# Two transformer blocks: gated recurrence, convolution, feed-forward, then attention branches

A Trainium2 kernel in Tile, and a series of changes to it. Each change is traced through the code, then its result is given.

The kernel handles 256 tokens of width 2048 as two tiles of 128 tokens, and splits activations and weights into high and low F32R parts whose products TensorE sums in PSUM banks. `proj` leaves tokens on partitions and 512 weight columns along the bank, while `proj_t` leaves weight columns on partitions and the tokens of both parts along the bank. The first block runs a bidirectional gated recurrence, a short convolution and a gated feed-forward; the second runs a 31-tap convolution, causal attention with forget gates and attention over a memory. ScalarE and VectorE evacuate the banks, all weight matrices but the forget gates' eight columns arrive through `split` from rotating pools, and the framework derives the semaphores from the tiles that each instruction reads and writes.

## The inputs

The reference program's inputs, by name, type and shape:

~~~text
x: float32 [1, 256, 2048]
attn_norm_w: float32 [1, 2048]
w_in: float32 [1, 2048, 8192]
lb_fwd: float32 [1, 1024]
lb_bwd: float32 [1, 1024]
hgrn_norm_w: float32 [1, 1024]
conv_w: float32 [1, 3, 1024]
w_out: float32 [1, 2048, 2048]
ffn_norm_w: float32 [1, 2048]
w_gate_up: float32 [1, 2048, 11264]
w_down: float32 [1, 5632, 2048]
final_norm_w: float32 [2048]
mem_2: float32 [1, 256, 2048]
norm_g_2: float32 [1, 2048]
mem_norm_g_2: float32 [1, 2048]
w_in_2: float32 [1, 2048, 6664]
b_f_2: float32 [1, 8]
conv_w_2: float32 [1, 31, 512]
conv_b_2: float32 [1, 512]
conv_ln_g_2: float32 [1, 512]
conv_ln_b_2: float32 [1, 512]
w_conv_pw_2: float32 [1, 512, 512]
w_mem_kv_2: float32 [1, 2048, 1024]
w_out_2: float32 [1, 2048, 2048]
final_g_2: float32 [2048]
~~~

## The kernel

This version passes the check below.

~~~python
from contextlib import ExitStack
import concourse.bass as bass
import concourse.tile as tile
from concourse import mybir
from concourse.masks import make_identity
from concourse._compat import with_exitstack
F32 = mybir.dt.float32
F32R = mybir.dt.float32r
I32 = mybir.dt.int32
U8 = mybir.dt.uint8
AF = mybir.ActivationFunctionType
ALU = mybir.AluOpType
AX = mybir.AxisListType
PSUM = bass.MemoryType.PSUM
D = 2048
T = 256
NT = 2
CW = 512
KT = 16
DFF = 5632
EPS = 1e-6
NEG = -3.0e38
EXPLN = "natural_log_exp_and_others"
@with_exitstack
def tile_two_blocks(
    ctx, tc, x, attn_norm_w, w_in, lb_fwd, lb_bwd, hgrn_norm_w, conv_w, w_out, ffn_norm_w,
    w_gate_up, w_down, final_norm_w, mem_2, norm_g_2, mem_norm_g_2, w_in_2, b_f_2, conv_w_2,
    conv_b_2, conv_ln_g_2, conv_ln_b_2, w_conv_pw_2, w_mem_kv_2, w_out_2, final_g_2, out,
):
    nc = tc.nc
    x, mem, out = x[0], mem_2[0], out[0]
    w_in, w_out, w_gate_up, w_down = w_in[0], w_out[0], w_gate_up[0], w_down[0]
    w_in2, w_pw, w_kv, w_out2 = w_in_2[0], w_conv_pw_2[0], w_mem_kv_2[0], w_out_2[0]
    const = ctx.enter_context(tc.tile_pool(name="const", bufs=1))
    small = ctx.enter_context(tc.tile_pool(name="small", bufs=3))
    wraw = ctx.enter_context(tc.tile_pool(name="wraw", bufs=4))
    wsp = ctx.enter_context(tc.tile_pool(name="wsp", bufs=4))
    upool = ctx.enter_context(tc.tile_pool(name="upool", bufs=8))
    dram = ctx.enter_context(tc.tile_pool(name="dram", bufs=1, space=bass.MemoryType.DRAM))
    lowp = ctx.enter_context(tc.tile_pool(name="lowp", bufs=2))
    pmm = ctx.enter_context(tc.tile_pool(name="pmm", bufs=5, space=PSUM))
    phd = ctx.enter_context(tc.tile_pool(name="phd", bufs=3, space=PSUM))
    def stt(out, in0, scalar, in1, op0, op1):
        nc.vector.scalar_tensor_tensor(out=out, in0=in0, scalar=scalar, in1=in1, op0=op0, op1=op1)
    def tt(out, a, b, op):
        nc.vector.tensor_tensor(out=out, in0=a, in1=b, op=op)
    def ts(out, a, s1, op0, s2=None, op1=None):
        if op1 is None:
            nc.vector.tensor_scalar(out=out, in0=a, scalar1=s1, scalar2=None, op0=op0)
        else:
            nc.vector.tensor_scalar(out=out, in0=a, scalar1=s1, scalar2=s2, op0=op0, op1=op1)
    def act(out, in_, func=AF.Copy, **kw):
        nc.scalar.activation(out=out, in_=in_, func=func, **kw)
    def cols(src, c, n=CW):
        return src[:, c * n:(c + 1) * n].rearrange("(t p) d -> p t d", p=128)
    def bank(shape):
        return phd.tile(shape, F32, tag="h", name="h")
    def rep(a, n):
        return a.unsqueeze(1).to_broadcast([128, n, a.shape[-1]])
    def new_unit():
        return upool.tile([128, 4, 2, T], F32R, tag="u", name="u")
    def transposed(src, j):
        ps = bank([128, 2, T])
        for a in range(2):
            for t in range(NT):
                nc.tensor.transpose(
                    out=ps[:, a, t * 128:(t + 1) * 128], in_=src(t, 2 * j + a), identity=ident
                )
        return ps
    def unit_from(src, scale):
        u = new_unit()
        for j in range(2):
            ps = transposed(src, j)
            for a in range(2):
                k = 2 * j + a
                act(u[:, k, 0], ps[:, a], scale=scale(k))
                stt(u[:, k, 1], ps[:, a], scale(k), u[:, k, 0].bitcast(F32), ALU.mult, ALU.subtract)
        return u
    def unit_split(u, src, k0, n):
        hi = u[:, k0:k0 + n, 0]
        act(hi, src)
        tt(u[:, k0:k0 + n, 1], src, hi.bitcast(F32), ALU.subtract)
    more_raw = []
    def split(w, r0, nk, c0, n, pool=wsp):
        with tc.high_priority(4000):
            raw = (more_raw[-1] if more_raw else wraw).tile([128, nk, n], F32, tag="raw", name="raw")
            more_raw.reverse()
            nc.sync.dma_start(
                out=raw, in_=w[r0:r0 + nk * 128, c0:c0 + n].rearrange("(k p) n -> p k n", p=128)
            )
            wh = pool.tile([128, nk, n], F32R, tag="wh", name="wh")
            wl = pool.tile([128, nk, n], F32R, tag="wl", name="wl")
            act(wh, raw)
            tt(wl, raw, wh.bitcast(F32), ALU.subtract)
        return wh, wl
    def mm_bank():
        return pmm.tile([128, CW], F32, tag="p", name="p")
    def proj(units, w, c0, first_nk=2, after=None):
        pt = [mm_bank() for t in range(NT)]
        last = len(units) - 1
        for i, (u, r0) in enumerate(units):
            if callable(u):
                u = u()
            nk = first_nk if i == 0 else 2
            for k0 in range(0, 4, nk):
                wh, wl = split(w, r0 + k0 * 128, nk, c0, CW)
                for a in range(nk):
                    k = k0 + a
                    for t in range(NT):
                        sl = slice(t * 128, (t + 1) * 128)
                        st, sp = i == 0 and k == 0, i == last and k == 3
                        nc.tensor.matmul(pt[t], lhsT=u[:, k, 0, sl], rhs=wh[:, a], start=st, stop=False)
                        nc.tensor.matmul(pt[t], lhsT=u[:, k, 0, sl], rhs=wl[:, a], start=False, stop=False)
                        nc.tensor.matmul(pt[t], lhsT=u[:, k, 1, sl], rhs=wh[:, a], start=False, stop=sp)
            if after is not None:
                after(i)
        return pt
    def proj_t(units, w, c0, dst):
        pt = [mm_bank() for f in range(4)]
        last = len(units) - 1
        for i, (u, r0) in enumerate(units):
            for k0 in (0, 2):
                wh, wl = split(w, r0 + k0 * 128, 2, c0, CW)
                for f in range(4):
                    fs = slice(f * 128, (f + 1) * 128)
                    for a in range(2):
                        k = k0 + a
                        st, sp = i == 0 and k == 0, i == last and k == 3
                        both = u[:, k].rearrange("p a t -> p (a t)")
                        if sp:
                            nc.tensor.matmul(pt[f][:, :T], lhsT=wl[:, a, fs], rhs=u[:, k, 0], start=False, stop=False)
                            nc.tensor.matmul(pt[f], lhsT=wh[:, a, fs], rhs=both, start=False, stop=True)
                        else:
                            nc.tensor.matmul(pt[f], lhsT=wh[:, a, fs], rhs=both, start=st, stop=False)
                            nc.tensor.matmul(pt[f][:, :T], lhsT=wl[:, a, fs], rhs=u[:, k, 0], start=False, stop=False)
        with tc.high_priority(4000):
            for f in range(4):
                low = lowp.tile([128, T], F32, tag="low", name="low")
                act(low, pt[f][:, T:])
                tt(dst[:, f], pt[f][:, :T], low, ALU.add)
    def dense(units):
        return [(u, 512 * i) for i, u in enumerate(units)]
    def new_stats():
        return small.tile([128, NT, 4, 6], F32, tag="bst", name="bst")
    def stats_piece(st, src, c):
        for t in range(NT):
            nc.vector.bn_stats(out=st[:, t, c], in_=src(t))
    def inv_root(dst, ms, n):
        ts(ms, ms, EPS, ALU.add)
        nc.gpsimd.tensor_tensor(out=dst, in0=ms, in1=mhalf[:, :n], op=ALU.pow)
    def mean_square(mv, n):
        ms = small.tile([128, n], F32, tag="ms", name="ms")
        tt(ms, mv[:, :, 0], mv[:, :, 0], ALU.mult)
        tt(ms, ms, mv[:, :, 1], ALU.add)
        return ms
    def rstd_of(st, name):
        mv = small.tile([128, NT, 2], F32, tag="mv", name="mv")
        for t in range(NT):
            nc.vector.bn_aggr(out=mv[:, t], in_=st[:, t])
        r = const.tile([128, NT], F32, name=name)
        inv_root(r, mean_square(mv, NT), NT)
        return r
    def along_free(r, pool, name):
        ps = bank([128, T])
        for t in range(NT):
            nc.tensor.matmul(
                ps[:, t * 128:(t + 1) * 128], lhsT=r[:, t:t + 1].to_broadcast([128, 128]), rhs=ident,
                start=True, stop=True,
            )
        b = pool.tile([128, T], F32, name=name, bufs=1)
        nc.vector.tensor_copy(out=b, in_=ps)
        return b
    ident = const.tile([128, 128], F32, name="ident")
    make_identity(nc, ident)
    mhalf = const.tile([128, 4], F32, name="mhalf")
    nc.vector.memset(mhalf, -0.5)
    vectors = [
        ("mng", mem_norm_g_2[0], 16), ("attn", attn_norm_w[0], 16), ("lbf", lb_fwd[0], 8),
        ("lbb", lb_bwd[0], 8), ("hnw", hgrn_norm_w[0], 8), ("ffn", ffn_norm_w[0], 16),
        ("fin", final_norm_w, 16), ("ng", norm_g_2[0], 16), ("cvb", conv_b_2[0], 4),
        ("lng", conv_ln_g_2[0], 4), ("lnb", conv_ln_b_2[0], 4),
    ]
    off, nv = {}, 0
    for name, _, n in vectors:
        off[name] = nv
        nv += n
    cm = const.tile([128, nv], F32, name="cm")
    cw3 = const.tile([128, 24], F32, name="cw3")
    cw31 = const.tile([128, 124], F32, name="cw31")
    vm = const.tile([16, 128], F32, name="vm")
    nc.scalar.dma_start(out=vm, in_=vectors[0][1].rearrange("(a b) -> a b", b=128))
    def rows_to_columns(dst, src, n):
        ps = bank([128, n])
        nc.tensor.transpose(out=ps, in_=src, identity=ident[:n, :n])
        nc.vector.tensor_copy(out=dst, in_=ps)
    def col(name, k):
        o = off[name] + k
        return cm[:, o:o + 1]
    cmm = const.tile([128, 16], F32, name="cmm")
    hg = ExitStack()
    hp1 = hg.enter_context(tc.tile_pool(name="hp1", bufs=1))
    hp2 = hg.enter_context(tc.tile_pool(name="hp2", bufs=2))
    mk_d = dram.tile([128, 4, T], F32, name="mk_d")
    mv_d = dram.tile([128, NT, CW], F32, name="mv_d")
    st_m = new_stats()
    mp = []
    def load_mem(c):
        p = hp1.tile([128, NT, CW], F32, tag=("sc0", "sc1")[c % 2], name="mp")
        with tc.high_priority(4000):
            nc.sync.dma_start(out=p, in_=cols(mem, c))
        mp.append(p)
    warm = hp1.tile([128, 128], F32, tag="t0", name="warm")
    nc.vector.memset(warm, 0.0)
    wps = bank([128, 128])
    for i in range(6):
        nc.tensor.matmul(wps, lhsT=warm, rhs=warm, start=True, stop=True)
    load_mem(0)
    rows_to_columns(cmm, vm, 16)
    mu = []
    def mem_unit(c):
        def build():
            p = mp[c]
            u = unit_from(
                lambda t, k: p[:, t, k * 128:(k + 1) * 128], lambda k: cmm[:, 4 * c + k:4 * c + k + 1]
            )
            mu.append(u)
            return u
        return build
    st = new_stats()
    xp = []
    def load_x(c):
        p = hp1.tile([128, NT, CW], F32, tag=("sc0", "sc1", "ff", "fb")[c], name="xp")
        with tc.high_priority(4000):
            nc.sync.dma_start(out=p, in_=cols(x, c))
        xp.append(p)
    def ahead(i):
        if i < 3:
            load_mem(i + 1)
        else:
            load_x(0)
    pt_k = proj([(mem_unit(c), 512 * c) for c in range(4)], w_kv, 0, 1, ahead)
    for c in range(4):
        stats_piece(st_m, lambda t: mp[c][:, t], c)
    rsm = rstd_of(st_m, "rsm")
    with tc.tile_pool(name="rows", bufs=1) as rows:
        vb = rows.tile([nv, 128], F32, name="vb")
        for name, src, n in vectors:
            nc.gpsimd.dma_start(
                out=vb[off[name]:off[name] + n], in_=src.rearrange("(a b) -> a b", b=128)
            )
        v3 = rows.tile([24, 128], F32, name="v3")
        nc.gpsimd.dma_start(out=v3, in_=conv_w[0].rearrange("t (c p) -> (t c) p", p=128))
        v31 = rows.tile([124, 128], F32, name="v31")
        nc.gpsimd.dma_start(out=v31, in_=conv_w_2[0].rearrange("t (c p) -> (t c) p", p=128))
        rows_to_columns(cm, vb, nv)
        rows_to_columns(cw3, v3, 24)
        rows_to_columns(cw31, v31, 124)
    wfg = const.tile([128, 16], F32, name="wfg")
    tt(wfg, cm[:, off["fin"]:off["fin"] + 16], cm[:, off["ng"]:off["ng"] + 16], ALU.mult)
    lb = const.tile([128, 16], F32, name="lb")
    onem = const.tile([128, 16], F32, name="onem")
    lsum = small.tile([128, 16], F32, tag="lsum", name="lsum", bufs=1)
    lbp = cm[:, off["lbf"]:off["lbf"] + 16]
    tt(lb, lbp, lbp, ALU.subtract)
    act(lb, lb, AF.Exp)
    nc.vector.reciprocal(out=lsum, in_=lb)
    tt(lb, lb, lsum, ALU.mult)
    tt(lb, lb, lb, ALU.subtract)
    ts(onem, lb, -1.0, ALU.mult, 1.0, ALU.add)
    masks = hp1.tile([128, 5, 128], U8, name="masks")
    with tc.tile_pool(name="mk", bufs=1) as mkp:
        ia = mkp.tile([128, 128], I32, name="ia")
        ib = mkp.tile([128, 128], I32, name="ib")
        nc.gpsimd.iota(ia, pattern=[[0, 128]], base=0, channel_multiplier=1)
        nc.gpsimd.iota(ib, pattern=[[1, 128]], base=0, channel_multiplier=0)
        tt(ia, ia, ib, ALU.bitwise_xor)
        for l in range(5):
            ts(ib, ia, l, ALU.logical_shift_right)
            ts(masks[:, l], ib, 1, ALU.is_equal)
    cums = const.tile([128, T], F32, name="cums")
    nc.gpsimd.memset(cums, 1.0)
    nc.gpsimd.affine_select(
        out=cums[:, :128], in_=cums[:, :128], pattern=[[1, 128]], compare_op=ALU.is_ge, fill=0.0,
        base=0, channel_multiplier=-1,
    )
    cmask = const.tile([128, 128], F32, name="cmask")
    nc.gpsimd.memset(cmask, 0.0)
    nc.gpsimd.affine_select(
        out=cmask, in_=cmask, pattern=[[-1, 128]], compare_op=ALU.is_ge, fill=NEG,
        base=0, channel_multiplier=1,
    )
    bfb = const.tile([128, 8], F32, name="bfb")
    nc.gpsimd.dma_start(out=bfb, in_=b_f_2[0].partition_broadcast(128))
    def evac(pt, dst, scale, func=AF.Copy):
        for t in range(NT):
            if scale is None:
                act(dst[:, t], pt[t], func)
            else:
                act(dst[:, t], pt[t], func, scale=scale[:, t:t + 1])
    def head_src(tok):
        return lambda t, k: tok[:, t, k * 128:(k + 1) * 128]
    def arr(tag, pool=None):
        return (pool or hp1).tile([128, 4, T], F32, tag=tag, name=tag)
    tok = arr("z", hp2).rearrange("p (t a) b -> p t (a b)", t=NT)
    evac(pt_k, tok, rsm)
    mkT = arr("y")
    for j in range(2):
        act(mkT[:, 2 * j:2 * j + 2], transposed(head_src(tok), j))
    nc.scalar.dma_start(out=mk_d, in_=mkT)
    pt_v = proj(dense(mu), w_kv, 512, 2, lambda i: load_x(i + 1) if i < 3 else None)
    with tc.high_priority(4000):
        for c in range(4):
            stats_piece(st, lambda t: xp[c][:, t], c)
        rs0 = rstd_of(st, "rs0")
        xu = []
        for c in range(4):
            for t in range(NT):
                ts(xp[c][:, t], xp[c][:, t], rs0[:, t:t + 1], ALU.mult)
            xu.append(unit_from(head_src(xp[c]), lambda k, c=c: col("attn", 4 * c + k)))
    mvt = arr("z", hp2).rearrange("p (t a) b -> p t (a b)", t=NT)
    evac(pt_v, mvt, rsm)
    nc.scalar.dma_start(out=mv_d, in_=mvt)
    win = dense(xu)
    def flat(a):
        return a.rearrange("p h t -> p (h t)")
    def v3w(a, w):
        return flat(a).rearrange("p (m two w) -> p m two w", two=2, w=w)
    def products(k, q, s, t):
        ps = bank([128, 4, 128])
        for h in range(4):
            nc.tensor.matmul(
                ps[:, h], lhsT=k[:, h, s * 128:(s + 1) * 128], rhs=q[:, h, t * 128:(t + 1) * 128],
                start=True, stop=True,
            )
        return ps
    def gates(d, hf, q, f, k, qf):
        z = arr("z", hp2)
        proj_t(win, w_in, 1024 * (1 + d) + 512 * hf, z)
        act(f, z, AF.Sigmoid)
        act(k, z, AF.Sigmoid, scale=-1.0)
        for h in range(4):
            o = 8 * d + 4 * hf + h
            ts(f[:, h], f[:, h], onem[:, o:o + 1], ALU.mult, lb[:, o:o + 1], ALU.add)
            ts(k[:, h], k[:, h], onem[:, o:o + 1], ALU.mult)
        tt(qf, q, f, ALU.mult)
    def recurrence_scores(q, fs, kf, kb, qf, qb):
        sc = [arr(f"sc{s}") for s in range(NT)]
        kt = arr("kt", hp2)
        tt(kt, kf, kb, ALU.add)
        for s in range(NT):
            ps = products(kt, q, s, s)
            act(sc[s][:, :, s * 128:(s + 1) * 128], ps)
        tot = [flat(f) for f in fs]
        spare = [hp1.tile([128, 2 * T], F32, tag=f"t{d}", name=f"t{d}") for d in range(2)]
        for l in range(7):
            w = 1 << l
            m = 4 * T // (2 * w)
            kt, qt = arr("kt", hp2), arr("qt", hp2)
            act(v3w(kt, w)[:, :, 0], v3w(kf, w)[:, :, 0])
            act(v3w(kt, w)[:, :, 1], v3w(kb, w)[:, :, 1])
            act(v3w(qt, w)[:, :, 0], v3w(qb, w)[:, :, 0])
            act(v3w(qt, w)[:, :, 1], v3w(qf, w)[:, :, 1])
            for s in range(NT):
                ps = products(kt, qt, s, s)
                dst = sc[s][:, :, s * 128:(s + 1) * 128]
                if l < 5:
                    nc.vector.copy_predicated(
                        out=dst, mask=masks[:, l:l + 1].to_broadcast([128, 4, 128]), data=ps
                    )
                else:
                    for b in range(0, 128, w):
                        o = b + w if (b // w) % 2 == 0 else b - w
                        act(dst[b:b + w, :, o:o + w], ps[b:b + w, :, o:o + w])
            tf, tb = (a[:, :2 * m].rearrange("p (m two) -> p m two", two=2) for a in tot)
            bc = [128, m, w]
            def scale(a, half, by, other):
                a = v3w(a, w)[:, :, half]
                tt(a, a, by[:, :, other:other + 1].to_broadcast(bc), ALU.mult)
            scale(kf, 0, tf, 1)
            scale(qf, 1, tf, 0)
            scale(kb, 1, tb, 0)
            scale(qb, 0, tb, 1)
            if l < 6:
                for d, a in enumerate((tf, tb)):
                    tt(spare[d][:, :m].unsqueeze(2), a[:, :, 0:1], a[:, :, 1:2], ALU.mult)
                tot, spare = spare, tot
        act(sc[0][:, :, 128:], products(kf, qf, 0, 1))
        act(sc[1][:, :, :128], products(kb, qb, 1, 0))
        return sc
    mixed = {}
    for hf in range(2):
        z = arr("z", hp2)
        q = arr("q")
        proj_t(win, w_in, 512 * hf, z)
        act(q, z, AF.Sigmoid)
        tt(q, q, z, ALU.mult)
        fs = [arr("ff"), arr("fb")]
        ks = [arr("kf"), arr("kb")]
        qs = [arr("qf"), arr("qb")]
        for d in range(2):
            gates(d, hf, q, fs[d], ks[d], qs[d])
        sc = recurrence_scores(q, fs, ks[0], ks[1], qs[0], qs[1])
        v = hp1.tile([128, NT, CW], F32, tag="v", name="v")
        evac(proj(win, w_in, 3072 + 512 * hf), v, None)
        sg = hp1.tile([128, NT, CW], F32, tag="sg", name="sg")
        pt = proj(win, w_in, 4096 + 512 * hf)
        evac(pt, sg, None, AF.Sigmoid)
        for t in range(NT):
            tt(sg[:, t], pt[t], sg[:, t], ALU.mult)
        for t in range(NT):
            o = bank([128, 4, 128])
            for h in range(4):
                for s in range(NT):
                    nc.tensor.matmul(
                        o[:, h], lhsT=sc[s][:, h, t * 128:(t + 1) * 128],
                        rhs=v[:, s, h * 128:(h + 1) * 128], start=s == 0, stop=s == 1,
                    )
            bst = small.tile([128, 4, 6], F32, tag="hst", name="hst")
            mv = small.tile([128, 4, 2], F32, tag="hmv", name="hmv")
            for h in range(4):
                nc.vector.bn_stats(out=bst[:, h], in_=o[:, h])
                nc.vector.bn_aggr(out=mv[:, h], in_=bst[:, h])
            ro = small.tile([128, 4], F32, tag="ro", name="ro")
            inv_root(ro, mean_square(mv, 4), 4)
            for h in range(4):
                hs = slice(h * 128, (h + 1) * 128)
                stt(sg[:, t, hs], o[:, h], ro[:, h:h + 1], sg[:, t, hs], ALU.mult, ALU.mult)
        mixed[hf] = unit_from(head_src(sg), lambda k, hf=hf: col("hnw", 4 * hf + k))
    for hf in range(2):
        z = arr("z", hp2)
        proj_t(win, w_in, 6144 + 512 * hf, z)
        z2 = arr("z", hp2)
        proj_t(win, w_in, 7168 + 512 * hf, z2)
        y = arr("y")
        for j in range(2):
            up = hp1.tile([128, 2, T + 2], F32, tag="up", name="up")
            nc.gpsimd.memset(up[:, :, 0:1], 0.0)
            nc.gpsimd.memset(up[:, :, T + 1:T + 2], 0.0)
            tt(up[:, :, 1:T + 1], z[:, 2 * j:2 * j + 2], z2[:, 2 * j:2 * j + 2], ALU.mult)
            for a in range(2):
                k = 2 * j + a
                w = [cw3[:, 8 * i + 4 * hf + k:8 * i + 4 * hf + k + 1] for i in range(3)]
                act(y[:, k], up[:, a, 0:T], scale=w[0])
                for i in (1, 2):
                    stt(y[:, k], up[:, a, i:i + T], w[i], y[:, k], ALU.mult, ALU.add)
        z3 = arr("z", hp2)
        proj_t(win, w_in, 5120 + 512 * hf, z3)
        tt(y, y, z3, ALU.mult)
        u = new_unit()
        unit_split(u, y, 0, 4)
        mixed[2 + hf] = u
    hg.close()
    xpool = ctx.enter_context(tc.tile_pool(name="xpool", bufs=1))
    X = xpool.tile([128, NT, D], F32, name="X")
    def xc(c):
        return lambda t: X[:, t, c * CW:(c + 1) * CW]
    def xk(c):
        return lambda t, k: X[:, t, c * CW + k * 128:c * CW + (k + 1) * 128]
    def residual(pt, c):
        for t in range(NT):
            tt(xc(c)(t), pt[t], xc(c)(t), ALU.add)
    for c in range(4):
        nc.sync.dma_start(out=X[:, :, c * CW:(c + 1) * CW], in_=cols(x, c))
    mix_units = [(mixed[i], 512 * i) for i in (0, 2, 1, 3)]
    st = new_stats()
    x1u = []
    for c in range(4):
        residual(proj(mix_units, w_out, c * CW), c)
        x1u.append(unit_from(xk(c), lambda k, c=c: col("ffn", 4 * c + k)))
        stats_piece(st, xc(c), c)
    rs1 = rstd_of(st, "rs1")
    ff = ExitStack()
    fp = ff.enter_context(tc.tile_pool(name="fp", bufs=2))
    more_raw.extend([wraw, ff.enter_context(tc.tile_pool(name="wraw2", bufs=4))])
    def hidden_unit(u, f):
        h = fp.tile([128, NT, CW], F32, tag="g", name="g")
        evac(proj(dense(x1u), w_gate_up, f * CW), h, rs1, AF.Silu)
        pt = proj(dense(x1u), w_gate_up, DFF + f * CW)
        for t in range(NT):
            stt(h[:, t], pt[t], rs1[:, t:t + 1], h[:, t], ALU.mult, ALU.mult)
        for j in range(2):
            ps = transposed(head_src(h), j)
            hi = u[:, 2 * j:2 * j + 2, 0]
            act(hi, ps)
            tt(u[:, 2 * j:2 * j + 2, 1], ps, hi.bitcast(F32), ALU.subtract)
    st = new_stats()
    x2u = []
    for part in (range(0, 6), range(6, 11)):
        gu = []
        for f in part:
            i = len(gu)
            if i < 4:
                u = new_unit()
            else:
                u = fp.tile([128, 4, 2, T], F32R, tag=f"x{i}", name=f"x{i}", bufs=1)
            hidden_unit(u, f)
            gu.append((u, f * CW))
        for c in range(4):
            residual(proj(gu, w_down, c * CW), c)
            if part[-1] == 10:
                x2u.append(unit_from(xk(c), lambda k, c=c: wfg[:, 4 * c + k:4 * c + k + 1]))
                stats_piece(st, xc(c), c)
    more_raw.clear()
    ff.close()
    rsf = rstd_of(st, "rsf")
    def square_sum(src, total):
        n = src.shape[-1]
        junk = lowp.tile([128, CW], mybir.dt.bfloat16, tag="low", name="sq")
        act(junk[:, :n], src, AF.Square, accum_out=total)
    sums = small.tile([128, NT, 4], F32, tag="sums", name="sums", bufs=1)
    def row_weight(w, c):
        b = xpool.tile([128, CW], F32, tag="rw", name="rw", bufs=2)
        nc.sync.dma_start(out=b, in_=w[c * CW:(c + 1) * CW].partition_broadcast(128))
        return b
    for c in range(4):
        fb = row_weight(final_norm_w, c)
        for t in range(NT):
            stt(xc(c)(t), xc(c)(t), rsf[:, t:t + 1], fb, ALU.mult, ALU.mult)
            square_sum(xc(c)(t), sums[:, t, c:c + 1])
    r2 = const.tile([128, NT], F32, name="r2")
    ms = small.tile([128, NT], F32, tag="ms", name="ms")
    nc.vector.tensor_reduce(out=ms, in_=sums, axis=AX.X, op=ALU.add)
    ts(ms, ms, 1.0 / D, ALU.mult)
    inv_root(r2, ms, NT)
    r12 = const.tile([128, NT], F32, name="r12")
    tt(r12, rsf, r2, ALU.mult)
    r12s = const.tile([128, NT], F32, name="r12s")
    ts(r12s, r12, 128.0 ** -0.5, ALU.mult)
    bp = ExitStack()
    bp1 = bp.enter_context(tc.tile_pool(name="bp1", bufs=1))
    bp2 = bp.enter_context(tc.tile_pool(name="bp2", bufs=2))
    w2u = dense(x2u)
    def gate2(c0):
        sg = bp2.tile([128, 4, T], F32, tag="sg", name="sg", bufs=3)
        proj_t(w2u, w_in2, c0, sg)
        tt(sg, sg, rep(r12b, 4), ALU.mult)
        act(sg, sg, AF.Silu)
        return sg
    def to_heads(c0, scale, tag):
        dst = bp1.tile([128, 4, T], F32, tag=tag, name=tag)
        proj_t(w2u, w_in2, c0, dst)
        tt(dst, dst, rep(scale, 4), ALU.mult)
        return dst
    sig = bp1.tile([128, 4, T], F32, tag="sig", name="sig")
    proj_t(w2u, w_in2, 512, sig)
    r12b = along_free(r12, bp1, "r12b")
    r12sb = along_free(r12s, bp1, "r12sb")
    tt(sig, sig, rep(r12b, 4), ALU.mult)
    act(sig, sig, AF.Sigmoid)
    tt(sig, sig, rep(r12b, 4), ALU.mult)
    up = bp1.tile([128, 4, T + 30], F32, name="up31")
    nc.gpsimd.memset(up[:, :, 0:30], 0.0)
    proj_t(w2u, w_in2, 0, up[:, :, 30:])
    tt(up[:, :, 30:], up[:, :, 30:], sig, ALU.mult)
    acc = bp1.tile([128, 4, T], F32, name="acc")
    def wk(i, k):
        return cw31[:, 4 * i + k:4 * i + k + 1]
    for k in range(4):
        act(acc[:, k], up[:, k, 0:T], AF.Identity, scale=wk(0, k), bias=col("cvb", k))
    def taps(lo, hi):
        for i in range(lo, hi):
            for k in range(4):
                stt(acc[:, k], up[:, k, i:i + T], wk(i, k), acc[:, k], ALU.mult, ALU.add)
    def conv_norm():
        ln = bp1.tile([128, NT, CW], F32, tag="sig", name="ln")
        for t in range(NT):
            ps = bank([128, 4, 128])
            for k in range(4):
                nc.tensor.transpose(out=ps[:, k], in_=acc[:, k, t * 128:(t + 1) * 128], identity=ident)
            bst = small.tile([128, 6], F32, tag="lst", name="lst")
            mv = small.tile([128, 2], F32, tag="lmv", name="lmv")
            nc.vector.bn_stats(out=bst, in_=ps.rearrange("p a b -> p (a b)"))
            nc.vector.bn_aggr(out=mv, in_=bst)
            rl = small.tile([128, 1], F32, tag="rl", name="rl")
            inv_root(rl, mv[:, 1:2], 1)
            ts(ln[:, t].rearrange("p (a b) -> p a b", b=128), ps, mv[:, 0:1], ALU.subtract, rl, ALU.mult)
        z = bp1.tile([128, 4, T], F32, tag="acc", name="acc")
        u = new_unit()
        for j in range(2):
            ps = transposed(head_src(ln), j)
            for a in range(2):
                k = 2 * j + a
                act(z[:, k], ps[:, a], AF.Silu, scale=col("lng", k), bias=col("lnb", k))
            unit_split(u, z[:, 2 * j:2 * j + 2], 2 * j, 2)
        return u
    biased = [bp1.tile([128, NT, T], F32, name=f"biased{i}") for i in range(2)]
    for b in biased:
        nc.gpsimd.memset(b[:, 0, 128:], NEG)
    def halves(a):
        return a.rearrange("p t (b k) -> p (t b) k", k=128)
    def attend(qT, kT, vt, sg, causal, hbase=0, cq=None, ckb=None):
        u = new_unit()
        for pair in range(2):
            probs = []
            for a in range(2):
                h = 2 * pair + a
                ps = bank([128, NT, T])
                pT = bp2.tile([128, 4, 128], F32, tag="pT", name="pT")
                p2 = bp2.tile([128, NT, T], F32, tag="p", name="p")
                s = biased[a] if causal else ps
                nm = small.tile([128, NT], F32, tag="nm", name="nm")
                tot = small.tile([128, NT], F32, tag="tot", name="tot")
                for t in range(NT):
                    n = (t + 1) * 128 if causal else T
                    nc.tensor.matmul(
                        ps[:, t, :n], lhsT=qT[:, h, t * 128:(t + 1) * 128], rhs=kT[:, h, :n],
                        start=True, stop=True,
                    )
                if causal:
                    for t in range(NT):
                        n = (t + 1) * 128
                        stt(s[:, t, :n], ps[:, t, :n], cq[:, t, hbase + h:hbase + h + 1],
                            ckb[:, h, :n], ALU.add, ALU.subtract)
                    diag = halves(s)[:, 0::3]
                    tt(diag, diag, rep(cmask, 2), ALU.add)
                nc.vector.tensor_reduce(out=nm, in_=s, axis=AX.X, op=ALU.max, negate=True)
                for t in range(NT):
                    n = (t + 1) * 128 if causal else T
                    act(p2[:, t, :n], s[:, t, :n], AF.Exp, bias=nm[:, t:t + 1], accum_out=tot[:, t:t + 1])
                nc.vector.reciprocal(out=tot, in_=tot)
                for t in range(NT):
                    n = (t + 1) * 128 if causal else T
                    ts(p2[:, t, :n], p2[:, t, :n], tot[:, t:t + 1], ALU.mult)
                trp = bank([128, 4, 128])
                blk = 0
                for s0 in range(NT):
                    for t in range(s0 if causal else 0, NT):
                        nc.tensor.transpose(
                            out=trp[:, blk], in_=p2[:, t, s0 * 128:(s0 + 1) * 128], identity=ident
                        )
                        blk += 1
                act(pT[:, :blk], trp[:, :blk])
                probs.append(pT.rearrange("p b q -> p (b q)"))
            o = bank([128, 2, T])
            for a in range(2):
                hs = slice((2 * pair + a) * 128, (2 * pair + a + 1) * 128)
                nc.tensor.matmul(o[:, a], lhsT=vt[:, 0, hs], rhs=probs[a][:, :T], start=True, stop=False)
                if causal:
                    nc.tensor.matmul(
                        o[:, a, 128:], lhsT=vt[:, 1, hs], rhs=probs[a][:, T:T + 128], start=False, stop=True
                    )
                else:
                    nc.tensor.matmul(
                        o[:, a], lhsT=vt[:, 1, hs], rhs=probs[a][:, T:], start=False, stop=True
                    )
            y = sg[:, 2 * pair:2 * pair + 2]
            tt(y, o, y, ALU.mult)
            unit_split(u, y, 2 * pair, 2)
        return u
    ck_d = dram.tile([8, T], F32, name="ck_d")
    logf = bp1.tile([128, NT, 8], F32, name="logf")
    cq = bp1.tile([128, NT, 8], F32, name="cq")
    forget_state = {}
    def forget_logs(step):
        if step == 0:
            raw = bp1.tile([128, KT, 8], F32, name="rawf")
            nc.sync.dma_start(out=raw, in_=w_in2[:, 4608:4616].rearrange("(k p) n -> p k n", p=128))
            w = bp2.tile([128, KT, 2, 8], F32R, tag="pT", name="wf")
            act(w[:, :, 0], raw)
            tt(w[:, :, 1], raw, w[:, :, 0].bitcast(F32), ALU.subtract)
            pt = mm_bank()
            for k in range(KT):
                u = x2u[k // 4]
                nc.tensor.matmul(
                    pt[:16], lhsT=w[:, k].rearrange("p a n -> p (a n)"),
                    rhs=u[:, k % 4].rearrange("p a t -> p (a t)"), start=k == 0, stop=k == KT - 1,
                )
            f16 = bp1.tile([16, 2, T], F32, tag="ckb", name="f16")
            nc.vector.tensor_copy(out=f16, in_=pt[:16].rearrange("p (a t) -> p a t", a=2))
            forget_state["f16"] = f16
        elif step == 1:
            f16 = forget_state["f16"]
            ps = bank([128, 2, NT, 16])
            for a in range(2):
                for t in range(NT):
                    nc.tensor.transpose(
                        out=ps[:, a, t], in_=f16[:, a, t * 128:(t + 1) * 128], identity=ident[:16, :16]
                    )
            z4 = bp1.tile([128, 2, NT, 16], F32, name="z4")
            nc.vector.tensor_copy(out=z4, in_=ps)
            z = bp1.tile([128, NT, 8], F32, name="zf")
            e = bp1.tile([128, NT, 8], F32, name="ef")
            tt(z, z4[:, 1, :, 8:], z4[:, 1, :, :8], ALU.add)
            tt(z, z, z4[:, 0, :, 8:], ALU.add)
            tt(z, z, z4[:, 0, :, :8], ALU.add)
            for t in range(NT):
                stt(z[:, t], z[:, t], r12[:, t:t + 1], bfb, ALU.mult, ALU.add)
            with tc.high_priority(4000):
                nc.scalar.preload_act_table_set(EXPLN)
            act(e, z, AF.Abs)
            act(e, e, AF.Exp, scale=-1.0)
            act(e, e, AF.Ln, bias=1.0)
            stt(logf, z, 0.0, e, ALU.min, ALU.subtract)
        elif step == 2:
            ps = bank([128, NT, 8])
            nc.tensor.matmul(ps[:, 0], lhsT=cums[:, :128], rhs=logf[:, 0], start=True, stop=True)
            nc.tensor.matmul(ps[:, 1], lhsT=cums[:, 128:], rhs=logf[:, 0], start=True, stop=False)
            nc.tensor.matmul(ps[:, 1], lhsT=cums[:, :128], rhs=logf[:, 1], start=False, stop=True)
            nc.vector.tensor_copy(out=cq, in_=ps)
            ps = bank([8, T])
            nc.tensor.matmul(ps, lhsT=logf[:, 0], rhs=cums, start=True, stop=False)
            nc.tensor.matmul(ps[:, 128:], lhsT=logf[:, 1], rhs=cums[:, :128], start=False, stop=True)
            ck = lowp.tile([8, T], F32, tag="low", name="ck")
            nc.vector.tensor_copy(out=ck, in_=ps)
            nc.scalar.dma_start(out=ck_d, in_=ck)
    def key_bias(hf):
        ckb = bp1.tile([128, 4, T], F32, tag="ckb", name="ckb")
        nc.scalar.dma_start(
            out=ckb.rearrange("p h t -> p (h t)"),
            in_=ck_d[4 * hf:4 * hf + 4].rearrange("h t -> (h t)").partition_broadcast(128),
        )
        return ckb
    def fox_half(hf, between):
        sg = gate2(4616 + 512 * hf)
        between(0)
        qT = to_heads(1536 + 512 * hf, r12sb, "fq")
        between(1)
        kT = to_heads(2560 + 512 * hf, r12b, "fk")
        between(2)
        ckb = key_bias(hf)
        vt = bp1.tile([128, NT, CW], F32, tag="fv", name="fv")
        evac(proj(w2u, w_in2, 3584 + 512 * hf), vt, r12)
        between(3)
        return attend(qT, kT, vt, sg, True, 4 * hf, cq, ckb)
    mkT = bp1.tile([128, 4, T], F32, name="mkT")
    nc.scalar.dma_start(out=mkT, in_=mk_d)
    mvt = bp1.tile([128, NT, CW], F32, name="mvt")
    nc.scalar.dma_start(out=mvt, in_=mv_d)
    yu = {}
    yu[1] = fox_half(0, lambda i: (forget_logs(i), taps(1 + 3 * i, 4 + 3 * i)))
    sg = gate2(6152)
    taps(13, 16)
    mqT = to_heads(5640, r12sb, "mq")
    taps(16, 19)
    yu[3] = attend(mqT, mkT, mvt, sg, False)
    zu = []
    yu[2] = fox_half(1, lambda i: taps(19 + 4 * i, 23 + 4 * i) if i < 3 else zu.append(conv_norm()))
    sg = gate2(1024)
    yc = bp1.tile([128, 4, T], F32, tag="sig", name="yc")
    proj_t([(zu[0], 0)], w_pw, 0, yc)
    tt(yc, yc, sg, ALU.mult)
    yu[0] = new_unit()
    unit_split(yu[0], yc, 0, 4)
    out_units = [(yu[i], 512 * i) for i in (1, 3, 2, 0)]
    sums = small.tile([128, NT, 3], F32, tag="fsum", name="fsum", bufs=1)
    ms = small.tile([128, NT], F32, tag="ms", name="ms")
    for c in range(3):
        residual(proj(out_units, w_out2, c * CW), c)
        fb = row_weight(final_g_2, c)
        for t in range(NT):
            square_sum(xc(c)(t), sums[:, t, c:c + 1])
            tt(xc(c)(t), xc(c)(t), fb, ALU.mult)
    nc.vector.tensor_reduce(out=ms, in_=sums, axis=AX.X, op=ALU.add)
    ts(ms, ms, 1.0 / D, ALU.mult, EPS, ALU.add)
    bp.close()
    lw = ctx.enter_context(tc.tile_pool(name="lw", bufs=6))
    fb = row_weight(final_g_2, 3)
    parts = []
    for u, r0 in out_units:
        for k0 in (0, 2):
            pool = lw if len(parts) < 6 else wsp
            parts.append((u, k0, split(w_out2, r0 + k0 * 128, 2, 3 * CW, CW, pool)))
    for t in range(NT):
        sl = slice(t * 128, (t + 1) * 128)
        n = CW if t == 0 else CW // 2
        for c0 in range(0, CW, n):
            pt = mm_bank()[:, :n]
            cs = slice(c0, c0 + n)
            for i, (u, k0, (wh, wl)) in enumerate(parts):
                for a in range(2):
                    k = k0 + a
                    first, sp = i == 0 and a == 0, i == 7 and a == 1
                    nc.tensor.matmul(pt, lhsT=u[:, k, 0, sl], rhs=wh[:, a, cs], start=first, stop=False)
                    nc.tensor.matmul(pt, lhsT=u[:, k, 0, sl], rhs=wl[:, a, cs], start=False, stop=False)
                    nc.tensor.matmul(pt, lhsT=u[:, k, 1, sl], rhs=wh[:, a, cs], start=False, stop=sp)
            last = xc(3)(t)[:, cs]
            tt(last, pt, last, ALU.add)
            part = small.tile([128, 1], F32, tag="part", name="part")
            square_sum(last, part)
            stt(ms[:, t:t + 1], part, 1.0 / D, ms[:, t:t + 1], ALU.mult, ALU.add)
        r3 = small.tile([128, 1], F32, tag="r3", name="r3")
        nc.gpsimd.tensor_tensor(out=r3, in0=ms[:, t:t + 1], in1=mhalf[:, :1], op=ALU.pow)
        rows = out[t * 128:(t + 1) * 128]
        for c in (1, 0, 3, 2):
            y = xc(c)(t)
            if c == 3:
                stt(y, y, r3, fb, ALU.mult, ALU.mult)
            elif c == 1:
                ts(y, y, r3, ALU.mult)
            else:
                act(y, y, scale=r3)
            eng = nc.sync if c % 2 else nc.scalar
            eng.dma_start(out=rows[:, c * CW:(c + 1) * CW], in_=y)
_INS = [
    "x", "attn_norm_w", "w_in", "lb_fwd", "lb_bwd", "hgrn_norm_w", "conv_w", "w_out", "ffn_norm_w",
    "w_gate_up", "w_down", "final_norm_w", "mem_2", "norm_g_2", "mem_norm_g_2", "w_in_2", "b_f_2",
    "conv_w_2", "conv_b_2", "conv_ln_g_2", "conv_ln_b_2", "w_conv_pw_2", "w_mem_kv_2", "w_out_2",
    "final_g_2",
]
_OUTS = [((1, 256, 2048), "float32")]
def kernel(**inputs):
    import numpy as _np
    import concourse.bacc as _bacc
    import concourse.tile as _tile
    from concourse import mybir as _mybir
    from concourse.bass_utils import run_bass_kernel_spmd as _run
    nc = _bacc.Bacc("TRN2", target_bir_lowering=False, num_devices=1)
    arrays, args = {}, []
    for name in _INS:
        a = _np.ascontiguousarray(inputs[name])
        arrays[f"in_{name}_dram"] = a
        args.append(
            nc.dram_tensor(f"in_{name}_dram", a.shape, _mybir.dt.from_np(a.dtype), kind="ExternalInput").ap()
        )
    for i, (shape, dtype) in enumerate(_OUTS):
        dt = _mybir.dt.from_np(_np.dtype(dtype))
        args.append(nc.dram_tensor(f"out_{i}_dram", shape, dt, kind="ExternalOutput").ap())
    with _tile.TileContext(nc, schedule_with_timeline_sim=True) as tc:
        tile_two_blocks(tc, *args)
    r = _run(nc, [arrays], core_ids=[0])
    got = tuple(r.results[0][f"out_{i}_dram"] for i in range(len(_OUTS)))
    return got[0]
~~~

## The check

Each version is built for the chip and then run in the instruction-level simulator with its race detector on. The run must end, and the outputs must be finite and agree with the reference within bounds. A version can fail by a data race (a PSUM bank conflict among them), a semaphore race, a deadlock, NaN or inf, wrong values, a read of memory that it has not written, or a refusal by the build. The simulator fills memory that was never written with NaN and refuses most reads of bytes that still belong to an earlier tile. Tile gives a tile its slot at its first write; tiles of one tag take their slots in the order in which the code first writes them, while other ready work may be reordered; a deadlock over slots is found when the kernel is built.

## Change 1, to the kernel above

~~~diff
--- before.py
+++ after.py
@@ -95,6 +95,12 @@
         return wh, wl
     def mm_bank():
         return pmm.tile([128, CW], F32, tag="p", name="p")
+    def in_turn(a):
+        return a.rearrange("p (h b) -> p b h", h=2)
+    def ordered(a):
+        return a.rearrange("p (b h) -> p h b", h=2)
+    def two(a):
+        return a.rearrange("p (h b) -> p h b", h=2)
     def proj(units, w, c0, first_nk=2, after=None):
         pt = [mm_bank() for t in range(NT)]
         last = len(units) - 1
@@ -106,15 +112,19 @@
                 wh, wl = split(w, r0 + k0 * 128, nk, c0, CW)
                 for a in range(nk):
                     k = k0 + a
+                    mh, ml = in_turn(wh[:, a]), in_turn(wl[:, a])
                     for t in range(NT):
                         sl = slice(t * 128, (t + 1) * 128)
                         st, sp = i == 0 and k == 0, i == last and k == 3
-                        nc.tensor.matmul(pt[t], lhsT=u[:, k, 0, sl], rhs=wh[:, a], start=st, stop=False)
-                        nc.tensor.matmul(pt[t], lhsT=u[:, k, 0, sl], rhs=wl[:, a], start=False, stop=False)
-                        nc.tensor.matmul(pt[t], lhsT=u[:, k, 1, sl], rhs=wh[:, a], start=False, stop=sp)
+                        nc.tensor.matmul(pt[t], lhsT=u[:, k, 0, sl], rhs=mh, start=st, stop=False)
+                        nc.tensor.matmul(pt[t], lhsT=u[:, k, 0, sl], rhs=ml, start=False, stop=False)
+                        nc.tensor.matmul(pt[t], lhsT=u[:, k, 1, sl], rhs=mh, start=False, stop=sp)
             if after is not None:
                 after(i)
         return pt
+    def tokens_in_turn(u, k):
+        both = u[:, k].rearrange("p a (h b) -> p a b h", h=2)
+        return both, both[:, 0]
     def proj_t(units, w, c0, dst):
         pt = [mm_bank() for f in range(4)]
         last = len(units) - 1
@@ -126,18 +136,18 @@
                     for a in range(2):
                         k = k0 + a
                         st, sp = i == 0 and k == 0, i == last and k == 3
-                        both = u[:, k].rearrange("p a t -> p (a t)")
+                        both, high = tokens_in_turn(u, k)
                         if sp:
-                            nc.tensor.matmul(pt[f][:, :T], lhsT=wl[:, a, fs], rhs=u[:, k, 0], start=False, stop=False)
+                            nc.tensor.matmul(pt[f][:, :T], lhsT=wl[:, a, fs], rhs=high, start=False, stop=False)
                             nc.tensor.matmul(pt[f], lhsT=wh[:, a, fs], rhs=both, start=False, stop=True)
                         else:
                             nc.tensor.matmul(pt[f], lhsT=wh[:, a, fs], rhs=both, start=st, stop=False)
-                            nc.tensor.matmul(pt[f][:, :T], lhsT=wl[:, a, fs], rhs=u[:, k, 0], start=False, stop=False)
+                            nc.tensor.matmul(pt[f][:, :T], lhsT=wl[:, a, fs], rhs=high, start=False, stop=False)
         with tc.high_priority(4000):
             for f in range(4):
                 low = lowp.tile([128, T], F32, tag="low", name="low")
-                act(low, pt[f][:, T:])
-                tt(dst[:, f], pt[f][:, :T], low, ALU.add)
+                act(two(low), ordered(pt[f][:, T:]))
+                tt(two(dst[:, f]), ordered(pt[f][:, :T]), two(low), ALU.add)
     def dense(units):
         return [(u, 512 * i) for i, u in enumerate(units)]
     def new_stats():
@@ -294,9 +304,9 @@
     def evac(pt, dst, scale, func=AF.Copy):
         for t in range(NT):
             if scale is None:
-                act(dst[:, t], pt[t], func)
+                act(two(dst[:, t]), ordered(pt[t]), func)
             else:
-                act(dst[:, t], pt[t], func, scale=scale[:, t:t + 1])
+                act(two(dst[:, t]), ordered(pt[t]), func, scale=scale[:, t:t + 1])
     def head_src(tok):
         return lambda t, k: tok[:, t, k * 128:(k + 1) * 128]
     def arr(tag, pool=None):
@@ -406,7 +416,7 @@
         pt = proj(win, w_in, 4096 + 512 * hf)
         evac(pt, sg, None, AF.Sigmoid)
         for t in range(NT):
-            tt(sg[:, t], pt[t], sg[:, t], ALU.mult)
+            tt(two(sg[:, t]), ordered(pt[t]), two(sg[:, t]), ALU.mult)
         for t in range(NT):
             o = bank([128, 4, 128])
             for h in range(4):
@@ -458,7 +468,8 @@
         return lambda t, k: X[:, t, c * CW + k * 128:c * CW + (k + 1) * 128]
     def residual(pt, c):
         for t in range(NT):
-            tt(xc(c)(t), pt[t], xc(c)(t), ALU.add)
+            x_c = two(xc(c)(t))
+            tt(x_c, ordered(pt[t]), x_c, ALU.add)
     for c in range(4):
         nc.sync.dma_start(out=X[:, :, c * CW:(c + 1) * CW], in_=cols(x, c))
     mix_units = [(mixed[i], 512 * i) for i in (0, 2, 1, 3)]
~~~

The change makes `proj` and `proj_t` stream their moving operands with the two halves' columns alternating, and reads the banks back through `ordered` in `proj_t`, `evac`, the `sg` product and `residual`. Two things are to be checked: whether the `stt` in `hidden_unit` pairs each column of `pt[t]` with the same column of `h`, and whether `high` and `both` put each token in the same column of `pt[f]`.

`in_turn` views 512 weight columns as `p b h` with `h=2`, so `proj` leaves weight column 256h + b in bank column 2b + h. In `hidden_unit` the gate product passes through `evac`, whose `ordered(pt[t])` and `two(dst[:, t])` put column 256h + b back at that index of `h`. The up product is read by `stt(h[:, t], pt[t], rs1[:, t:t + 1], h[:, t], ALU.mult, ALU.mult)`, index by index. At index 1 the tile `h` holds gate column 1, and the bank holds up column 256. Only indices 0 and 511 map to themselves, so 510 of 512 pairs are mismatched.

`both` streams `p a b h` over 256 tokens, which puts token 128h + b in bank column 256a + 2b + h. `high` is `both[:, 0]` and puts the same token in column 2b + h. The two agree, and `ordered` undoes them.

The mispaired `h` is transposed, split into `u` and multiplied by `w_down`; `residual` adds those wrong sums into `X`, from which the second block and the output are computed.

Verdict: it gives wrong values.

Result: the version gave wrong values.

~~~text
output 0 (1, 256, 2048): relative error 1.373e+00 (under 2e-2 is asked for); farthest at (0, 38, 52): 2.8475050926208496 for -3.6142375469207764
~~~

## Change 2, to the kernel above

~~~diff
--- before.py
+++ after.py
@@ -95,6 +95,12 @@
         return wh, wl
     def mm_bank():
         return pmm.tile([128, CW], F32, tag="p", name="p")
+    def in_turn(a):
+        return a.rearrange("p (h b) -> p b h", h=2)
+    def ordered(a):
+        return a.rearrange("p (b h) -> p h b", h=2)
+    def two(a):
+        return a.rearrange("p (h b) -> p h b", h=2)
     def proj(units, w, c0, first_nk=2, after=None):
         pt = [mm_bank() for t in range(NT)]
         last = len(units) - 1
@@ -106,15 +112,19 @@
                 wh, wl = split(w, r0 + k0 * 128, nk, c0, CW)
                 for a in range(nk):
                     k = k0 + a
+                    mh, ml = in_turn(wh[:, a]), in_turn(wl[:, a])
                     for t in range(NT):
                         sl = slice(t * 128, (t + 1) * 128)
                         st, sp = i == 0 and k == 0, i == last and k == 3
-                        nc.tensor.matmul(pt[t], lhsT=u[:, k, 0, sl], rhs=wh[:, a], start=st, stop=False)
-                        nc.tensor.matmul(pt[t], lhsT=u[:, k, 0, sl], rhs=wl[:, a], start=False, stop=False)
-                        nc.tensor.matmul(pt[t], lhsT=u[:, k, 1, sl], rhs=wh[:, a], start=False, stop=sp)
+                        nc.tensor.matmul(pt[t], lhsT=u[:, k, 0, sl], rhs=mh, start=st, stop=False)
+                        nc.tensor.matmul(pt[t], lhsT=u[:, k, 0, sl], rhs=ml, start=False, stop=False)
+                        nc.tensor.matmul(pt[t], lhsT=u[:, k, 1, sl], rhs=mh, start=False, stop=sp)
             if after is not None:
                 after(i)
         return pt
+    def tokens_in_turn(u, k):
+        both = u[:, k].rearrange("p a (h b) -> p a b h", h=2)
+        return both, both[:, 0]
     def proj_t(units, w, c0, dst):
         pt = [mm_bank() for f in range(4)]
         last = len(units) - 1
@@ -126,18 +136,18 @@
                     for a in range(2):
                         k = k0 + a
                         st, sp = i == 0 and k == 0, i == last and k == 3
-                        both = u[:, k].rearrange("p a t -> p (a t)")
+                        both, high = tokens_in_turn(u, k)
                         if sp:
-                            nc.tensor.matmul(pt[f][:, :T], lhsT=wl[:, a, fs], rhs=u[:, k, 0], start=False, stop=False)
+                            nc.tensor.matmul(pt[f][:, :T], lhsT=wl[:, a, fs], rhs=high, start=False, stop=False)
                             nc.tensor.matmul(pt[f], lhsT=wh[:, a, fs], rhs=both, start=False, stop=True)
                         else:
                             nc.tensor.matmul(pt[f], lhsT=wh[:, a, fs], rhs=both, start=st, stop=False)
-                            nc.tensor.matmul(pt[f][:, :T], lhsT=wl[:, a, fs], rhs=u[:, k, 0], start=False, stop=False)
+                            nc.tensor.matmul(pt[f][:, :T], lhsT=wl[:, a, fs], rhs=high, start=False, stop=False)
         with tc.high_priority(4000):
             for f in range(4):
                 low = lowp.tile([128, T], F32, tag="low", name="low")
-                act(low, pt[f][:, T:])
-                tt(dst[:, f], pt[f][:, :T], low, ALU.add)
+                act(two(low), ordered(pt[f][:, T:]))
+                tt(two(dst[:, f]), ordered(pt[f][:, :T]), two(low), ALU.add)
     def dense(units):
         return [(u, 512 * i) for i, u in enumerate(units)]
     def new_stats():
@@ -294,9 +304,9 @@
     def evac(pt, dst, scale, func=AF.Copy):
         for t in range(NT):
             if scale is None:
-                act(dst[:, t], pt[t], func)
+                act(two(dst[:, t]), ordered(pt[t]), func)
             else:
-                act(dst[:, t], pt[t], func, scale=scale[:, t:t + 1])
+                act(two(dst[:, t]), ordered(pt[t]), func, scale=scale[:, t:t + 1])
     def head_src(tok):
         return lambda t, k: tok[:, t, k * 128:(k + 1) * 128]
     def arr(tag, pool=None):
@@ -406,7 +416,7 @@
         pt = proj(win, w_in, 4096 + 512 * hf)
         evac(pt, sg, None, AF.Sigmoid)
         for t in range(NT):
-            tt(sg[:, t], pt[t], sg[:, t], ALU.mult)
+            tt(two(sg[:, t]), ordered(pt[t]), two(sg[:, t]), ALU.mult)
         for t in range(NT):
             o = bank([128, 4, 128])
             for h in range(4):
@@ -458,7 +468,8 @@
         return lambda t, k: X[:, t, c * CW + k * 128:c * CW + (k + 1) * 128]
     def residual(pt, c):
         for t in range(NT):
-            tt(xc(c)(t), pt[t], xc(c)(t), ALU.add)
+            x_c = two(xc(c)(t))
+            tt(x_c, ordered(pt[t]), x_c, ALU.add)
     for c in range(4):
         nc.sync.dma_start(out=X[:, :, c * CW:(c + 1) * CW], in_=cols(x, c))
     mix_units = [(mixed[i], 512 * i) for i in (0, 2, 1, 3)]
@@ -477,7 +488,7 @@
         evac(proj(dense(x1u), w_gate_up, f * CW), h, rs1, AF.Silu)
         pt = proj(dense(x1u), w_gate_up, DFF + f * CW)
         for t in range(NT):
-            stt(h[:, t], pt[t], rs1[:, t:t + 1], h[:, t], ALU.mult, ALU.mult)
+            stt(two(h[:, t]), ordered(pt[t]), rs1[:, t:t + 1], two(h[:, t]), ALU.mult, ALU.mult)
         for j in range(2):
             ps = transposed(head_src(h), j)
             hi = u[:, 2 * j:2 * j + 2, 0]
~~~

The change alternates the two halves' columns in the moving operands of `proj` and `proj_t`, and reads their banks through `ordered` in `proj_t`, `evac`, the `sg` product, `residual` and `hidden_unit`. Two things are to be checked: whether every reader of a bank from `proj` restores the column order of the weights, and whether `high` and `both` add each token into the same column of `pt[f]`.

A matmul computes `lhsT.T @ rhs` (the Trainium skill, "TensorE: Matmul & The Clock Gate"), so moving column n becomes bank column n. The three matmuls per `k` and `t` in `proj` take `mh`, `ml` and `mh`, all through `in_turn`, and so add weight column 256h + b into bank column 2b + h. The banks are read by `evac`, by the `tt` into `sg`, by the `stt` in `hidden_unit` and by `residual`. Each pairs `ordered(pt[t])`, whose element [h, b] is bank column 2b + h, with a `two` view, whose element [h, b] is index 256h + b. Every reader restores weight order. `forget_logs` and the last output chunk fill their own banks from plain operands and read them plainly.

In `proj_t`, `both` streams (a, b, h), so token 128h + b of part a lands in column 256a + 2b + h. `high` is `both[:, 0]`, which lands it in column 2b + h, the same as part 0. `ordered` over each 256-column half against `two(low)` and `two(dst[:, f])` returns it to index 128h + b, so the sums are unchanged.

Verdict: it passes the check.

Result: the version passed the check.

## Change 3, on top of change 2

~~~diff
--- before.py
+++ after.py
@@ -674,10 +674,11 @@
                 u = x2u[k // 4]
                 nc.tensor.matmul(
                     pt[:16], lhsT=w[:, k].rearrange("p a n -> p (a n)"),
-                    rhs=u[:, k % 4].rearrange("p a t -> p (a t)"), start=k == 0, stop=k == KT - 1,
+                    rhs=tokens_in_turn(u, k % 4)[0], start=k == 0, stop=k == KT - 1,
                 )
             f16 = bp1.tile([16, 2, T], F32, tag="ckb", name="f16")
-            nc.vector.tensor_copy(out=f16, in_=pt[:16].rearrange("p (a t) -> p a t", a=2))
+            for a in range(2):
+                nc.vector.tensor_copy(out=two(f16[:, a]), in_=ordered(pt[:16, a * T:(a + 1) * T]))
             forget_state["f16"] = f16
         elif step == 1:
             f16 = forget_state["f16"]
@@ -781,11 +782,12 @@
                 for a in range(2):
                     k = k0 + a
                     first, sp = i == 0 and a == 0, i == 7 and a == 1
-                    nc.tensor.matmul(pt, lhsT=u[:, k, 0, sl], rhs=wh[:, a, cs], start=first, stop=False)
-                    nc.tensor.matmul(pt, lhsT=u[:, k, 0, sl], rhs=wl[:, a, cs], start=False, stop=False)
-                    nc.tensor.matmul(pt, lhsT=u[:, k, 1, sl], rhs=wh[:, a, cs], start=False, stop=sp)
+                    mh, ml = in_turn(wh[:, a, cs]), in_turn(wl[:, a, cs])
+                    nc.tensor.matmul(pt, lhsT=u[:, k, 0, sl], rhs=mh, start=first, stop=False)
+                    nc.tensor.matmul(pt, lhsT=u[:, k, 0, sl], rhs=ml, start=False, stop=False)
+                    nc.tensor.matmul(pt, lhsT=u[:, k, 1, sl], rhs=mh, start=False, stop=sp)
             last = xc(3)(t)[:, cs]
-            tt(last, pt, last, ALU.add)
+            tt(two(last), ordered(pt), two(last), ALU.add)
             part = small.tile([128, 1], F32, tag="part", name="part")
             square_sum(last, part)
             stt(ms[:, t:t + 1], part, 1.0 / D, ms[:, t:t + 1], ALU.mult, ALU.add)
~~~

The change gives the matmuls of step 0 of `forget_logs` and of the last output chunk moving operands with alternating halves, and reads their banks through `ordered`. Two things are to be checked: whether the two copies into `f16` put each token of each `a` at its own index, and whether `in_turn` over `cs` and `ordered(pt)` are inverse for both values of `n`.

`tokens_in_turn(u, k % 4)[0]` streams 2 × 128 × 2 columns in the order (a, b, h), so all 16 matmuls of step 0 of `forget_logs` add token 128h + b of part a into column 256a + 2b + h of `pt[:16]`. The copy for `a` reads `ordered(pt[:16, a * T:(a + 1) * T])`, whose element [h, b] is column 256a + 2b + h, and writes `two(f16[:, a])`, whose element [h, b] is index 128h + b. The two copies fill 256 indices each, all 512 of `f16`, with each token at its own index for the transposes of step 1.

In the last chunk `n` is 512 for `t == 0` and 256 for `t == 1`, with `c0` 0 and 256. `in_turn(wh[:, a, cs])` sends offset h·n/2 + b of the slice to bank column 2b + h, and `ml` follows the same order. `ordered(pt)` over `n` columns reads 2b + h as [h, b], and `two(last)` places it at h·n/2 + b. With halves of 256 or 128 the maps are inverse, so `last` receives its own columns before `square_sum`.

Verdict: it passes the check.

Result: the version passed the check.

## Change 4, on top of change 3

~~~diff
--- before.py
+++ after.py
@@ -304,9 +304,9 @@
     def evac(pt, dst, scale, func=AF.Copy):
         for t in range(NT):
             if scale is None:
-                act(two(dst[:, t]), ordered(pt[t]), func)
+                act(dst[:, t], pt[t], func)
             else:
-                act(two(dst[:, t]), ordered(pt[t]), func, scale=scale[:, t:t + 1])
+                act(dst[:, t], pt[t], func, scale=scale[:, t:t + 1])
     def head_src(tok):
         return lambda t, k: tok[:, t, k * 128:(k + 1) * 128]
     def arr(tag, pool=None):
~~~

The change makes `evac` copy each bank `pt[t]` to `dst[:, t]` column by column, without `ordered` and `two`, in both of its branches. Two things are to be checked: whether the columns that `proj` leaves in `pt[t]` under `mh` and `ml` reach `dst` in the order its readers take, and whether the later products into `sg` and `h` pair the same columns of both factors.

`proj` streams `mh` and `ml` in `p b h` order, so bank column 2b + h holds weight column 256h + b. `evac` now runs `act(dst[:, t], pt[t], func)` or its scaled form, which copies bank column j to index j. In `tok`, index 1 therefore holds weight column 256. `transposed(head_src(tok), j)` takes indices 128k to 128k + 127 as head k, so partition 1 of head 0 in `mkT` is dimension 0 of head 2. `attend` multiplies that with dimension 1 of the query's head 0. The order reaching the readers is wrong, and `v`, `mvt` and `vt` are cut into heads in the same way.

The product into `sg` pairs `ordered(pt[t])` with `two(sg[:, t])`. At index 1 the first gives bank column 2, weight column 1; the second gives the sigmoid of weight column 256. The `stt` into `h` pairs up column 1 with the SiLU of gate column 256. Only 2 of 512 indices match.

The scrambled key copy `evac(pt_k, tok, rsm)` stands first in the code; the mispaired gates follow. Both kinds of wrong value enter the output.

Verdict: it gives wrong values.

Result: the version gave wrong values.

~~~text
output 0 (1, 256, 2048): relative error 1.374e+00 (under 2e-2 is asked for); farthest at (0, 24, 794): -3.3203189373016357 for 3.9170379638671875
~~~

## Change 5, on top of change 3

~~~diff
--- before.py
+++ after.py
@@ -136,13 +136,13 @@
                     for a in range(2):
                         k = k0 + a
                         st, sp = i == 0 and k == 0, i == last and k == 3
-                        both, high = tokens_in_turn(u, k)
+                        both = u[:, k].rearrange("p a t -> p (a t)")
                         if sp:
-                            nc.tensor.matmul(pt[f][:, :T], lhsT=wl[:, a, fs], rhs=high, start=False, stop=False)
+                            nc.tensor.matmul(pt[f][:, :T], lhsT=wl[:, a, fs], rhs=u[:, k, 0], start=False, stop=False)
                             nc.tensor.matmul(pt[f], lhsT=wh[:, a, fs], rhs=both, start=False, stop=True)
                         else:
                             nc.tensor.matmul(pt[f], lhsT=wh[:, a, fs], rhs=both, start=st, stop=False)
-                            nc.tensor.matmul(pt[f][:, :T], lhsT=wl[:, a, fs], rhs=high, start=False, stop=False)
+                            nc.tensor.matmul(pt[f][:, :T], lhsT=wl[:, a, fs], rhs=u[:, k, 0], start=False, stop=False)
         with tc.high_priority(4000):
             for f in range(4):
                 low = lowp.tile([128, T], F32, tag="low", name="low")
~~~

The change makes `proj_t` stream `u[:, k]` and `u[:, k, 0]` in stored token order instead of through `tokens_in_turn`, and leaves the reads of its banks as they are. Two things are to be checked: whether the `act` into `low` and the `tt` into `dst[:, f]` put each token at its own index, and whether `forget_logs` reads its bank in the order that `tokens_in_turn` streams.

`proj_t` streams `both` as `p (a t)`, so bank column 256a + j holds token j of part a, and the `wl` product over `u[:, k, 0]` adds token j into column j. The reads are `act(two(low), ordered(pt[f][:, T:]))` and `tt(two(dst[:, f]), ordered(pt[f][:, :T]), two(low), ALU.add)`. Element [h, b] of `ordered` is column 2b + h, and element [h, b] of `two` is index 128h + b. Index 1 of `dst[:, f]` thus receives token 2, and index 128 receives token 1. Only tokens 0 and 255 keep their index; the other 254 are moved.

`forget_logs` streams `tokens_in_turn(u, k % 4)[0]` and copies `ordered(pt[:16, a * T:(a + 1) * T])` into `two(f16[:, a])`. Token 128h + b returns to its index, so this place holds.

The scores in `sc` come from permuted `q` and keys, while `v` comes from `proj` with tokens in true order, so the products `sc[s]` with `v[:, s]` combine different tokens. The three-tap convolution over `up` also takes wrong neighbours, and `residual` adds the results to `X`.

Verdict: it gives wrong values.

Result: the version gave wrong values.

~~~text
output 0 (1, 256, 2048): relative error 1.349e+00 (under 2e-2 is asked for); farthest at (0, 143, 505): 4.290119647979736 for -2.494586706161499
~~~
